# A change to a kernel

A Trainium2 kernel in raw Bass for eight cores. Each change is traced through the code before it is run; then its result is given, and at the end why.

## The inputs

From the reference program:

~~~python
D_MODEL = 1024
BATCH = 16
SEQ = 4096
DEPTH = 1
GRID_W = 64
CTX_LEN = 256
POOL_WIDTH = 512
POOL_WINDOWS = (2, 4, 8, 16)
POOL_GROUPS = len(POOL_WINDOWS)
POOL_GC = POOL_WIDTH // POOL_GROUPS
N_HEADS = 16
N_KV_HEADS = 4
GROUP = N_HEADS // N_KV_HEADS
HEAD_DIM = 64
ATTN_WIDTH = N_HEADS * HEAD_DIM
KV_WIDTH = N_KV_HEADS * HEAD_DIM
WINDOW = 128
Q_BLOCK = 128
ROPE_BASE = 10000.0
ROPE_AXIS_DIM = HEAD_DIM // 2
EPS = 1e-6
NEG_INF = -1e30
SPLITS = (POOL_WIDTH, POOL_WIDTH, ATTN_WIDTH, KV_WIDTH, KV_WIDTH, ATTN_WIDTH, 2 * D_MODEL)
IN_WIDTH = POOL_WIDTH * 2 + ATTN_WIDTH * 2 + KV_WIDTH * 2 + 2 * D_MODEL
K_OFF = 2 * POOL_WIDTH + ATTN_WIDTH
V_OFF = K_OFF + KV_WIDTH
kernel_name = "hybrid_pool_window_gqa_dit_block"
def setup_inputs(seed: int = 0) -> dict:
    key = jax.random.key(seed)
    ks = jax.random.split(key, 16)
    f32 = jnp.float32
    nrm = lambda k, shp, s: jax.random.normal(k, shp, f32) * s
    return {
        "x": nrm(ks[0], (BATCH, SEQ, D_MODEL), 1.0),
        "c": nrm(ks[1], (BATCH, D_MODEL), 1.0),
        "ctx": nrm(ks[2], (BATCH, CTX_LEN, D_MODEL), 1.0),
        "c_ctx": nrm(ks[3], (D_MODEL,), 1.0),
        "w_mod": nrm(ks[4], (DEPTH, D_MODEL, 3 * D_MODEL), 0.5 * D_MODEL ** -0.5),
        "b_mod": nrm(ks[5], (DEPTH, 3 * D_MODEL), 0.02),
        "norm_pre_g": 1.0 + nrm(ks[6], (DEPTH, D_MODEL), 0.05),
        "norm_post_g": 1.0 + nrm(ks[7], (DEPTH, D_MODEL), 0.05),
        "w_in": nrm(ks[8], (DEPTH, D_MODEL, IN_WIDTH), D_MODEL ** -0.5),
        "pool_w": nrm(ks[9], (DEPTH, POOL_GROUPS, POOL_GC, POOL_GC), POOL_GC ** -0.5),
        "pool_scale": 0.5 + nrm(ks[10], (DEPTH, POOL_WIDTH), 0.1),
        "sink": nrm(ks[11], (DEPTH, N_HEADS), 0.5),
        "w_branch_a": nrm(ks[12], (DEPTH, POOL_WIDTH, D_MODEL), POOL_WIDTH ** -0.5),
        "w_branch_b": nrm(ks[13], (DEPTH, ATTN_WIDTH, D_MODEL), ATTN_WIDTH ** -0.5),
        "w_out": nrm(ks[14], (DEPTH, D_MODEL, D_MODEL), D_MODEL ** -0.5),
    }
~~~

## The kernel

This version passes the check below. Parts that the changes do not touch are left out, as marked.

~~~python
import numpy as np
from contextlib import ExitStack
import concourse.bass as bass
import concourse.mybir as mybir
from concourse.ap import AP
from concourse.bass_utils import run_bass_kernel_spmd
F32 = mybir.dt.float32
BF16 = mybir.dt.bfloat16
AF = mybir.ActivationFunctionType
ALU = mybir.AluOpType
D = 1024
NCORES = 8
# ... lines 13 to 17 left out
POOL_WINDOWS = (2, 4, 8, 16)
# ... lines 19 to 63 left out
def build_program(L):
    NT = L // 128
    TT = BPC * NT
    NR, NV, NH, NS = 4, 3, 4, 4
# ... lines 68 to 75 left out
    wa_d = din("w_a", [128, 4096])
# ... lines 77 to 84 left out
    mask_d = din("mask", [128, 256])
# ... lines 86 to 88 left out
    def view(t, off, dims):
        a = t[:]
        return AP(a.tensor, a.offset + off, [[a.ap[0][0], 128]] + [list(d) for d in dims])
# ... lines 92 to 97 left out
    def bf_at(t, off, dims):
        a = t[:].bitcast(BF16)
        return AP(a.tensor, a.offset + off, [list(a.ap[0])] + [list(d) for d in dims])
    with es:
        S = {n: es.enter_context(nc.semaphore(n)) for n in SEMS}
        def sb(name, shape, dt):
            return es.enter_context(nc.sbuf_tensor("s_" + name, list(shape), dt))
        W = sb("W", [128, NWB, 8, 512], BF16)
        Wa = sb("Wa", [128, 4, D], BF16)
# ... lines 107 to 111 left out
        maskb = sb("maskb", [128, 2, 128], BF16)
# ... lines 113 to 115 left out
        gg = sb("gg", [128, D], F32)
# ... lines 117 to 119 left out
        xs_ = [sb(f"xt{i}", [128, D], F32) for i in range(2)]
        xr = sb("xr", [128, D], F32)
# ... lines 122 to 125 left out
        scr = [sb(f"scr{i}", [128, 512], F32) for i in range(NS)]
# ... lines 127 to 133 left out
        sA = sb("sA", [128, 4, 142], F32)
        sB = sb("sB", [128, 3, 140], F32)
        ttmp = sb("ttmp", [128, 512], BF16)
        Gb = sb("Gb", [128, D], BF16)
        Ga = sb("Ga", [128, 512], BF16)
        Tm = [sb(f"Tm{i}", [128, 512], BF16) for i in range(2)]
        PT = sb("PT", [128, 5, 4, 512], BF16)
# ... lines 141 to 144 left out
        mg = sb("mg", [128, D], BF16)
        mgT = sb("mgT", [128, 8, 128], BF16)
        small = sb("small", [128, 48], F32)
        pb = [es.enter_context(nc.psum_tensor(f"pb{i}", [128, 512], F32)) for i in range(8)]
        pbT = [t[:].bitcast(BF16) for t in pb]
        consts, cT, sinkb, edge0, sc, mT = [xr[:, a:b] for a, b in ((368, 512), (400, 432), (432, 448), (448, 512), (48, 304), (304, 368))]
        scv = view(xr, 48, [[32, 8], [1, 4]])
        cTv = view(xr, 400, [[4, 8], [1, 4]])
        CT = [hTc, ybT[:]]
        STAGE = [f32_at(PT, 2048, [[1, D]]), f32_at(PT, 3072, [[1, D]]), f32_at(Wa, 0, [[1, D]]), f32_at(Wa, 1024, [[1, D]])]
        WM = [f32_at(wmf[0], 0, [[512, 8], [1, 512]]), f32_at(wmf[1], 0, [[512, 8], [1, 512]]),
              f32_at(W, 7 * 2048, [[512, 8], [1, 512]]), f32_at(W, 9 * 2048, [[512, 8], [1, 512]])]
        WM += [WM[1], WM[3]]
        grow, gout = xr[:, 512:1024], xr[:, 48:304]
        XSB = [xsb[:], bf_at(ub, 0, [[1, D]])]
# ... lines 160 to 165 stand in the diff
            return YA[t] if t in YA else ya[:]
        def rope_at(t, x, n):
            if t in (1, 2):
                return f32_at(mgT, (t - 1) * 256 + x * 128, [[0, n], [1, 128]])
            return f32_at(ropet, x * 128, [[0, n], [1, 128]])
        def xpv(off, g0, ng, n):
            return view(xp, g0 * XW + off, [[XW, ng], [1, n]])
        def khalf(t, h):
            return ((t + 1 - h) % NV) * 256 + 64 * h
# ... lines 175 to 183 stand in the diff
            return 3 if t in (1, TT - 1) and rd == 0 else BA[rd]
        def bq(t, i):
            return [1, 4][i] if t == 0 else BQ[i]
        OWN, CTX0, NEAR, FAR, CTX1 = range(5)
        def ends(t):
            return t % NT == 0, t % NT == NT - 1
        def pl_cnt(t):
            return 4 * (t + 1) + sum(4 for u in range(t + 1) if u % NT in (0, NT - 1))
# ... lines 192 to 203 left out
        def pe_program(pe):
            def tok(out, h, blk, c0, n):
                for k in range(8):
                    ins = pe.matmul(out=out, lhsT=h[:, k, :], rhs=W[:, blk, k, c0:c0 + n], start=(k == 0), stop=(k == 7))
                return ins
            def feat(bank, h, blk, nch, first=None):
                for c in range(nch):
                    for k in range(8):
                        if first is not None and c == 0:
                            pe.wait_ge(S["md_dn"], first + k + 1)
                        ins = pe.matmul(out=bank[:, c * 128:(c + 1) * 128], lhsT=W[:, blk, k, c * 128:(c + 1) * 128], rhs=h[:, k, :], start=(k == 0), stop=(k == 7))
                return ins
            def turn(out, src, ks=range(8)):
                for k in ks:
                    ins = pe.transpose(out=out[:, k * 128:(k + 1) * 128], in_=src[:, k * 128:(k + 1) * 128], identity=ident[:])
                return ins
            def mod_mm(blk, ks=range(8)):
                c0 = 128 if blk == 5 else 0
                bank = pb[BMOD[blk] if blk < 4 else BGATE]
                for k in ks:
                    for j in range(4):
                        ins = pe.matmul(out=bank[32 * j:32 * j + 32, c0:c0 + 128], lhsT=sc[:, k * 32:(k + 1) * 32], rhs=WM[blk][:, k, j * 128:(j + 1) * 128],
                                        start=(k == 0), stop=(k == 7))
                return ins
            def fin(blk):
                pe.wait_ge(S["row_dn"], blk + 1)
                pe.matmul(out=pb[BFIN[blk]][:, blk * 16:(blk + 1) * 16], lhsT=scr[blk % 2][:, 0:128], rhs=view(sel, 0, [[1, 16]]),
                          start=True, stop=True).then_inc(S["fin_mm"], 1)
            def turn_front(n):
                pe.wait_ge(S["n_sc"], n + 1)
# ... lines 234 to 241 stand in the diff
                    ins.then_inc(S["fold_mm"], 1)
            def ctx_kv(i, j):
                pe.wait_ge(S["mdc_dn"], 8 * (i + 1))
                h = CT[j]
                bank = pb[BCTX[i]]
                feat(bank, h, 0, 2)
                tok(bank[:, 256:512], h, 0, 256, 256).then_inc(S["ctx_mm"], 1)
            def kv(t):
                h = hT[t % NH]
                if t > 1:
                    pe.wait_ge(S["md_dn"], 8 * (t + 1))
# ... lines 253 to 255 left out
            def xa(t):
                feat(pb[bxa(t)], hT[t % NH], 1, 4).then_inc(S["xa_mm"], 1)
            def q(t, i):
                feat(pb[bq(t, i)], hT[t % NH], 2 + i, 4).then_inc(S["q_mm"], 1)
            def gb(t, i):
                tok(pb[BGB[i]][:], hT[t % NH], 4 + i, 0, 512).then_inc(S["gb_mm"], 1)
            def ga(t):
                feat(pb[BGA], hT[t % NH], 6, 4).then_inc(S["ga_mm"], 1)
            def gm(t, i):
                tok(pb[BGM[i]][:], hT[t % NH], 7 + i, 0, 512).then_inc(S["gm_mm"], 1)
            def A(t, rd):
                if rd == 0:
                    pe.wait_ge(S["ya_dn"], t + 1)
                for k in range(4):
                    ins = pe.matmul(out=pb[ba(t, rd)][:], lhsT=ya_of(t)[:, k * 128:(k + 1) * 128], rhs=Wa[:, k, rd * 512:(rd + 1) * 512], start=(k == 0), stop=(k == 3))
                ins.then_inc(S["A_mm"], 1)
            def B(t, rd):
# ... lines 273 to 276 left out
                for k in range(8):
                    ins = pe.matmul(out=pb[BB[rd]][:], lhsT=ybT_of(t)[:, k, :], rhs=Wb[:, k, rd * 512:(rd + 1) * 512], start=(k == 0), stop=(k == 7))
                ins.then_inc(S["B_mm"], 1)
            def out(t, nb, bank, src):
                for k in range(8):
                    ins = pe.matmul(out=pb[bank][:], lhsT=src[:, k, :], rhs=Wo[:, k, nb * 512:(nb + 1) * 512], start=(k == 0), stop=(k == 7))
                ins.then_inc(S["o_mm"], 1)
            def scores(p, v):
# ... lines 285 to 288 left out
                for x in range(2):
                    for g in range(4):
# ... lines 291 to 296 left out
                        if halves:
                            for h, (ko, qo, dims, n) in enumerate(halves):
                                ins = pe.matmul(out=bank[64 * h:64 * h + 64, 0:n], lhsT=pview(kTp, 32 * g, 32, ko + x * 128, [[1, 64]]),
                                                rhs=pview(qq, 32 * g, 32, x * 512 + qo, dims), start=(x == 0), stop=(x == 1))
                        else:
# ... lines 302 to 307 left out
                            ins = pe.matmul(out=bank[:], lhsT=lk, rhs=pview(qq, 32 * g, 32, x * 512, [[1, 512]]), start=(x == 0), stop=(x == 1))
                        if x == 1:
                            ins.then_inc(S["sc_mm"], 1)
            def pv(p, g):
# ... lines 312 to 316 left out
                for r in range(4):
                    for v in range(5):
                        ins = pe.matmul(out=bank[:, r * 128:r * 128 + 65], lhsT=PT[:, v, g, r * 128:(r + 1) * 128], rhs=vals[v], start=(v == 0), stop=(v == 4))
# ... lines 320 to 355 left out
            def gate_alone(t, b0):
# ... lines 357 to 360 left out
                if t:
                    pe.wait_ge(S["gA_dn"], 2 * t)
# ... lines 363 to 372 left out
            for p in range(TT):
                gt = gate_tile(p)
                G, O, P, N2 = p >= 2, p >= 3, p + 1 < TT, p + 2 < TT
                if p == 0:
                    pe.wait_ge(S["q_mul"], 2)
                    pe.wait_ge(S["md_dn"], 16)
                    pe.wait_ge(S["ctx_cp"], 2)
                else:
                    pe.wait_ge(S["yb_dn"], 4 * p)
                    if p >= 3:
                        pe.wait_ge(S["gm_th"], 4 * gated(p))
# ... lines 384 to 393 stand in the diff
                pe.wait_ge(S["k_cmb"], 4 * (p + 1))
                scores(p, OWN)
                if P:
                    if p == 0:
                        pe.wait_ge(S["q_mul"], 4)
                    elif p >= 3:
                        pe.wait_ge(S["gB_dn"], 2 * gated(p))
                    kv(p + 1)
                if p:
                    pe.wait_ge(S["ga_dn"], p)
                if G:
# ... lines 405 to 410 stand in the diff
                    pe.wait_ge(S["gb_dn"], 2 * p + 2)
                if p == 3:
                    pe.wait_ge(S["gA_dn"], 4)
                pe.wait_ge(S["ex_dn"], 20 * p + 2)
                scores(p, CTX0)
                if G:
                    pe.wait_ge(S["ex_dn"], 20 * p + 3)
                    if p == 2:
                        pe.wait_ge(S["wa_ld"], 16)
                    A(gt, 0)
                if O:
                    if p - 2 < FRONT - 1:
                        pe.wait_ge(S["mgT_cp"], p - 1)
                    else:
                        pe.wait_ge(S["mgT_tr"], 16 * (p - 2 - FRONT + 2))
                    pe.wait_ge(S["ex_dn"], 20 * p + 4)
                    out(p - 2, 0, BO[0], mgT)
                    if P:
                        pe.wait_ge(S["v_cp"], p + 2)
# ... lines 430 to 458 stand in the diff
                    if p == 2:
                        pe.wait_ge(S["w8_ld"], 16)
                    gm(gt, 1)
                if O:
                    pe.wait_ge(S["o_gn"], 2 * (p - 2) + 2)
                elif P:
                    pe.wait_ge(S["v_cp"], p + 2)
# ... lines 466 to 484 stand in the diff
                    pe.wait_ge(S["gm_th"], 4 * gt + 2)
                pe.wait_ge(S["ex_dn"], 20 * p + 14)
                scores(p, CTX1)
                pe.wait_ge(S["ex_dn"], 20 * p + 16)
                if G:
                    if p == 2:
                        pe.wait_ge(S["wb_ld"], 16)
                    B(gt, 0)
                    if p == 2:
                        pe.wait_ge(S["w9_ld"], 16)
                    gm(gt, 2)
                    if P:
                        pe.wait_ge(S["q_mul"], 4 * (p + 1) + 2)
                    A(gt, 1)
# ... lines 499 to 515 stand in the diff
                pv(p, 1)
                if G:
                    if p == 2:
                        pe.wait_ge(S["w10_ld"], 16)
                    gm(gt, 3)
                if p == 0:
                    pe.wait_ge(S["ex_dn"], 20)
                    ctx_kv(3, 1)
# ... lines 524 to 529 left out
                if G:
                    B(gt, 1)
                if N2 and p + 2 <= FRONT:
                    pe.wait_ge(S["n_sc"], p + 7)
                    pe.wait_ge(S["yb_dn"], 4 * p + 2)
                    turn(pbT[BTX], xsb).then_inc(S["trx_mm"], 1)
                if G:
# ... lines 537 to 553 stand in the diff
                if P:
                    if G:
                        pe.wait_ge(S["gA_dn"], 2 * gt + 2)
                    elif p == 0:
                        pe.wait_ge(S["gb_dn"], 2)
# ... lines 559 to 575 stand in the diff
            pe.wait_ge(S["mg_dn"], 2 * t + 1)
            turn(pbT[0], mg, range(4)).then_inc(S["tmg_mm"], 1)
            pe.wait_ge(S["mgT_tr"], 16 * (t - 1 - FRONT + 2))
            out(t - 1, 0, 3, mgT)
            out(t - 1, 1, 1, mgT)
            pe.wait_ge(S["mg_dn"], 2 * t + 2)
            pe.wait_ge(S["mgT_cp"], 3)
            turn(pbT[0], mg, range(4, 8)).then_inc(S["tmg_mm"], 1)
            pe.wait_ge(S["mgT_cp"], 4)
            out(t, 0, 5, hT[TT % NH])
            out(t, 1, 6, hT[TT % NH])
        def act_program(act):
            def n_sq(n, src):
                c = slot(n)
                if 1 <= n < 6:
                    act.wait_ge(S["n_sq"], n)
                act.activation(out=Gb[:] if n < 6 else xsb[:], in_=src, func=AF.Square, accum_out=small[:, c:c + 1]).then_inc(S["n_sq"], 1)
            def n_sc(n, src):
                c = slot(n)
                act.wait_ge(S["n_rs"], n + 1)
# ... lines 596 to 598 left out
            def ctx_kv(i, b, j):
                act.wait_ge(S["ctx_mm"], i + 1)
                act.activation(out=vc[b][:, j, :, 0:64], in_=view(pb[BCTX[i]], 256, [[64, 4], [1, 64]]), func=AF.Copy).then_inc(S["ctx_cp"], 1)
                act.activation(out=kTc[b][:, :, j * 128:(j + 1) * 128], in_=view(pb[BCTX[i]], 0, [[128, 2], [1, 128]]), func=AF.Copy).then_inc(S["ctx_cp"], 1)
            def v(t):
                if t == 0:
                    act.wait_ge(S["k_mul"], 1)
                else:
                    act.wait_ge(S["kv_mm"], t + 1)
                act.activation(out=Vr[t % NV][:, :, 0:64], in_=view(pb[bkv(t)], 256, [[64, 4], [1, 64]]), func=AF.Copy).then_inc(S["v_cp"], 1)
            def xa(t):
                act.wait_ge(S["xa_mm"], t + 1)
                if t >= 4:
                    act.wait_ge(S["pl_op"], pl_cnt(t - 3))
                act.activation(out=xpv(8 + (t % NR) * 128, 0, 4, 128), in_=view(pb[bxa(t)], 0, [[128, 4], [1, 128]]), func=AF.Copy).then_inc(S["xp_cp"], 1)
# ... lines 614 to 623 left out
            def gb(t, i):
                act.wait_ge(S["gb_mm"], 2 * t + i + 1)
                if i == 1:
                    act.wait_ge(S["gb_dn"], 2 * t + 1)
                elif t >= 1:
                    act.wait_ge(S["ga_dn"], t)
                tanh(ttmp[:], BGB[i]).then_inc(S["gb_th"], 1)
# ... lines 631 to 637 left out
            def o_sq(t, nb, bank):
                act.wait_ge(S["o_mm"], 2 * t + nb + 1)
                if nb == 0:
                    act.wait_ge(S["gb_dn"], 2 * min(max(t, 1) + 2, TT - 1) + 2)
                    if t >= 1:
                        act.wait_ge(S["o_st"], t)
                act.wait_ge(S["o_sq"], 2 * t + nb) if t or nb else None
                act.activation(out=ttmp[:], in_=pb[bank][:], func=AF.Square, accum_out=small[:, 3 + nb:4 + nb]).then_inc(S["o_sq"], 1)
# ... lines 646 to 661 left out
            n_sc(3, STAGE[1])
            ctx_kv(0, 0, 0)
            act.activation(out=esink[:], in_=sinkb, func=AF.Exp).then_inc(S["es_dn"], 1)
            act.wait_ge(S["st4_ld"], 16)
            n_sq(4, xs_[0][:])
            act.wait_ge(S["st5_ld"], 16)
            n_sq(5, xs_[1][:])
            ctx_kv(1, 0, 1)
            for p in range(TT):
                gt = gate_tile(p)
                G, O, P, N2 = p >= 2, p >= 3, p + 1 < TT, p + 2 < TT
# ... lines 673 to 693 stand in the diff
                ex(p, FAR)
                if N2:
                    t = p + 2
                    act.wait_ge(S["x0_ld"] if t % 2 == 0 else S["x1_ld"], 16 * (t // 2))
                    if t - 1 > FRONT:
                        act.wait_ge(S["hT_tr"], 16 * (t - 1 - FRONT))
                    elif t > 2:
# ... lines 701 to 716 stand in the diff
                act.wait_ge(S["ga_mm"], p + 1)
                act.wait_ge(S["gb_dn"], 2 * p + 2)
                if O:
                    act.wait_ge(S["o_sq"], 2 * (p - 1))
                tanh(ttmp[:], BGA).then_inc(S["ga_th"], 1)
                if P:
                    act.wait_ge(S["ga_dn"], p + 1)
                    gb(p + 1, 0)
                if p == 2:
# ... lines 726 to 741 stand in the diff
            act.wait_ge(S["tmg_mm"], 3)
            act.activation(out=view(hT[TT % NH], 0, [[1, 512]]), in_=pbT[0][:, 0:512], func=AF.Copy).then_inc(S["mgT_cp"], 1)
            act.wait_ge(S["ga_dn"], TT)
            o_sq(t - 1, 0, 3)
            act.wait_ge(S["tmg_mm"], 4)
            act.activation(out=view(hT[TT % NH], 512, [[1, 512]]), in_=pbT[0][:, 512:1024], func=AF.Copy).then_inc(S["mgT_cp"], 1)
            o_sq(t - 1, 1, 1)
            o_sq(t, 0, 5)
            o_sq(t, 1, 6)
        def dve_program(dve):
            def n_ss(n):
                c = slot(n)
                dve.wait_ge(S["n_sq"], n + 1)
                dve.tensor_scalar_add(out=small[:, c + 1:c + 2], in0=small[:, c:c + 1], scalar1=float(D * EPS)).then_inc(S["n_ss"], 1)
            def row(blk):
# ... lines 757 to 759 left out
                dve.tensor_copy(out=scr[blk % 2][:, 0:128], in_=pb[BMOD[blk]][:, 0:128]).then_inc(S["row_dn"], 1)
# ... lines 761 to 766 left out
            def modulate(dst, src, j, sem, ks=range(8)):
                for k in ks:
                    dve.tensor_scalar(out=dst[:, k, :], in0=src(k), scalar1=gs[:, k * 4 + j:k * 4 + j + 1], scalar2=sh[:, k * 4 + j:k * 4 + j + 1],
                                      op0=ALU.mult, op1=ALU.add).then_inc(S[sem], 1)
# ... lines 771 to 778 left out
            def fold_cp(ks):
                for k in ks:
                    dve.wait_ge(S["fold_mm"], k + 1)
                    dve.tensor_copy(out=W[:, 1, k, :], in_=pb[BFOLD[k]][:]).then_inc(S["foldV_cp"], 1)
# ... lines 783 to 796 left out
                dve.tensor_tensor(out=view(s, 256, [[128, 2], [1, 128]]), in0=view(bank, 128, [[-128, 2], [1, 128]]), in1=rope_at(t, 1, 2), op=ALU.mult).then_inc(S["k_mul"], 1)
            def qmul(t, bank, s, x):
                dve.tensor_tensor(out=view(s, 0, [[128, 4], [1, 128]]), in0=view(pb[bank], 0, [[128, 4], [1, 128]]), in1=rope_at(t, x, 4), op=ALU.mult).then_inc(S["q_mul"], 1)
            def q0(t):
                dve.wait_ge(S["q_mm"], 2 * t + 1)
                if t >= 4:
                    dve.wait_ge(S["mg_dn"], 2 * (t - 2))
                qmul(t, bq(t, 0), scr[0], 0)
                dve.wait_ge(S["k_cmb"], 4 * (t + 1))
                qmul(t, bq(t, 0), scr[1], 1)
            def q1(t):
                dve.wait_ge(S["q_mm"], 2 * t + 2)
                if t >= 4:
                    dve.wait_ge(S["o_ev"], 2 * (t - 2))
                qmul(t, bq(t, 1), scr[2], 1)
                qmul(t, bq(t, 1), scr[3], 0)
# ... lines 813 to 843 left out
            def gA(t, rd):
                dve.wait_ge(S["A_mm"], 2 * t + rd + 1)
                dve.wait_ge(S["gm_th"], 4 * t + 2 * rd + 1)
                if rd:
                    dve.wait_ge(S["q_cmb"], 2 * min(max(t, 1) + 3, TT))
                elif t:
                    dve.wait_ge(S["mg_dn"], 2 * t)
                gate(0, ba(t, rd), scr[3] if rd else ub).then_inc(S["gA_dn"], 1)
            def gB(t, rd):
                dve.wait_ge(S["B_mm"], 2 * t + rd + 1)
                dve.wait_ge(S["gm_th"], 4 * t + 2 * rd + 2)
                if rd == 0:
                    dve.wait_ge(S["q_cmb"], min(2 * max(t, 1) + 5, 2 * TT))
                gate(1, BB[rd], scr[0] if rd == 0 else scr[2]).then_inc(S["gB_dn"], 1)
            def gain(t, nb, bank, s):
                dve.wait_ge(S["o_sq"], 2 * t + nb + 1)
                if t % NT == 0 and nb == 0:
                    dve.wait_ge(S["gg_ld"], 16 * (t // NT + 1))
                if t < TT - 1 and nb == 0:
                    dve.wait_ge(S["q_cmb"], 2 * min(max(t, 1) + 3, TT))
                if t >= 1 and nb == 0:
                    dve.wait_ge(S["mg_dn"], 2 * t)
                dve.tensor_tensor(out=s[:], in0=pb[bank][:], in1=gg[:, nb * 512:(nb + 1) * 512], op=ALU.mult).then_inc(S["o_gn"], 1)
            def o_st(t):
                dve.wait_ge(S["o_sq"], 2 * t + 2)
                dve.scalar_tensor_tensor(out=small[:, 5:6], in0=small[:, 3:4], scalar=float(D * 16.0 * EPS), in1=small[:, 4:5], op0=ALU.add, op1=ALU.add).then_inc(S["o_st"], 1)
            def o_ev(t, nb, s, dst):
                dve.scalar_tensor_tensor(out=dst[:, nb * 512:(nb + 1) * 512], in0=s[:], scalar=small[:, 6:7], in1=dst[:, nb * 512:(nb + 1) * 512],
                                         op0=ALU.mult, op1=ALU.add).then_inc(S["o_ev"], 1)
            def pv(p, g):
# ... lines 874 to 876 left out
                dve.tensor_tensor(out=small[:, dn:dn + 4], in0=view(ob, 64, [[128, 4]]), in1=esink[:, 4 * g:4 * g + 4], op=ALU.add).then_inc(S["den_dn"], 1)
# ... lines 878 to 880 left out
                for r in range(4):
                    co = (4 * g + r) * 64
                    ins = dve.scalar_tensor_tensor(out=yb[:, co:co + 64], in0=ob[:, r * 128:r * 128 + 64], scalar=small[:, rc + r:rc + r + 1], in1=Gb[:, co:co + 64],
                                                   op0=ALU.mult, op1=ALU.mult)
                ins.then_inc(S["yb_dn"], 1)
            def silu(dst, bank):
                return dve.scalar_tensor_tensor(out=dst, in0=ttmp[:], scalar=1.0, in1=pb[bank][:], op0=ALU.add, op1=ALU.mult)
            def gb(t, i):
                dve.wait_ge(S["gb_th"], 2 * t + i + 1)
# ... lines 890 to 895 stand in the diff
                dve.tensor_tensor(out=gout, in0=pb[BGATE][:, 0:256], in1=grow[:, 0:256], op=ALU.add).then_inc(S["gt_dn"], 1)
                dve.wait_ge(S["gt_dn"], 1)
                dve.scalar_tensor_tensor(out=gout, in0=gout, scalar=32.0, in1=grow[:, 256:512], op0=ALU.mult, op1=ALU.mult).then_inc(S["gt_dn"], 1)
            dve.wait_ge(S["sc_th"], 1)
            dve.scalar_tensor_tensor(out=scv, in0=scv, scalar=1.0, in1=cTv, op0=ALU.add, op1=ALU.mult).then_inc(S["sc_dn"], 1)
# ... lines 901 to 913 left out
            dve.scalar_tensor_tensor(out=view(gs, 0, [[4, 8], [1, 4]]), in0=view(xr, 304 + 32, [[4, 8], [1, 4]]), scalar=1.0,
                                     in1=view(xr, 392, [[1, 8], [0, 4]]), op0=ALU.add, op1=ALU.mult).then_inc(S["end_dn"], 1)
# ... lines 916 to 927 left out
            for g in range(4):
                ins = dve.scalar_tensor_tensor(out=mg[:, g * 128:(g + 1) * 128], in0=gg[:, 512 + g * 128:640 + g * 128], scalar=-1.0 / POOL_WINDOWS[g],
                                               in1=gg[:, g * 128:(g + 1) * 128], op0=ALU.mult, op1=ALU.mult)
            ins.then_inc(S["wp_dn"], 1)
            mod_front(3, 1)
            q1(0)
            n_ss(4)
            n_ss(5)
            for p in range(TT):
                gt = gate_tile(p)
                G, O, P, N2 = p >= 2, p >= 3, p + 1 < TT, p + 2 < TT
                if P:
                    kmul(p + 1)
# ... lines 941 to 949 stand in the diff
                    gain(p - 2, 0, BO[0], scr[2])
                    gain(p - 2, 1, BO[1], scr[3])
                    o_st(p - 2)
                for hh in range(2):
                    dve.wait_ge(S["ex_dn"], 20 * p + 10 + 2 * hh)
                    if p == 0 and hh == 0:
                        dve.wait_ge(S["mk_ld"], 16)
                    mask(NEAR, hh, 0, 0, 0, 128)
                if O:
                    dve.wait_ge(S["o_rs"], p - 1)
                    dve.wait_ge(S["xr_ld"], 16 * (p - 1))
                    o_ev(p - 2, 0, scr[2], xr)
                    o_ev(p - 2, 1, scr[3], xr)
                for hh in range(2):
                    dve.wait_ge(S["ex_dn"], 20 * p + 14 + 2 * hh)
# ... lines 965 to 988 stand in the diff
                elif p > FRONT:
                    dve.wait_ge(S["ybT_tr"], 16 * (p - FRONT))
                else:
# ... lines 992 to 995 left out
                if G:
                    gB(gt, 1)
# ... lines 998 to 1000 left out
                if N2 and p + 2 > FRONT:
                    h = hT[(p + 2) % NH]
                    src = lambda k: h[:, k, :]
                    if p > 2:
                        dve.wait_ge(S["hT_tr"], 16 * (p + 2 - FRONT))
                elif N2:
                    h = hT[(p + 2) % NH]
                    src = lambda k: pbT[BTX][:, k * 128:(k + 1) * 128]
                    dve.wait_ge(S["trx_mm"], p + 1)
# ... lines 1010 to 1018 stand in the diff
                    gb(p + 1, 0)
                if p < FRONT:
                    dve.wait_ge(S["tyb_mm"], p + 1)
                    if p == 1:
                        dve.wait_ge(S["n_sc"], 8)
# ... lines 1024 to 1057 stand in the diff
            gA(t, 1)
            gB(t, 1)
            gain(t - 1, 0, 3, scr[1])
            dve.wait_ge(S["mg_dn"], 2 * t + 1)
            gain(t - 1, 1, 1, scr[0])
            o_st(t - 1)
            dve.wait_ge(S["mg_dn"], 2 * TT)
            gain(t, 0, 5, scr[2])
            dve.wait_ge(S["o_rs"], t)
            dve.wait_ge(S["xr_ld"], 16 * t)
            o_ev(t - 1, 0, scr[1], xr)
# ... lines 1069 to 1071 left out
            dve.wait_ge(S["o_rs"], TT)
# ... lines 1073 to 1075 left out
        def pool_program(pool):
            def cast(dst, src, sem):
                pool.dma_start(out=dst, in_=src).then_inc(S[sem], 16)
            def load(dst, src, sem):
                pool.dma_start(out=dst, in_=src).then_inc(S[sem], 16)
            def load_w(blk):
                cast(view(W, blk * 4096, [[1, 4096]]), win_d[blk], f"w{blk}_ld")
            def n_rs(n):
                c = slot(n)
                pool.wait_ge(S["n_ss"], n + 1)
                pool.tensor_tensor(out=small[:, c + 2:c + 3], in0=small[:, c + 1:c + 2], in1=mh[:], op=ALU.pow).then_inc(S["n_rs"], 1)
            def o_rs(t):
                pool.wait_ge(S["o_st"], t + 1)
                pool.tensor_tensor(out=small[:, 6:7], in0=small[:, 5:6], in1=mh[:], op=ALU.pow).then_inc(S["o_rs"], 1)
            def kcomb(t):
# ... lines 1091 to 1129 left out
            def merge(t, rd):
                pool.wait_ge(S["gB_dn"], 2 * t + rd + 1)
                if rd == 0 and t >= FRONT:
                    pool.wait_ge(S["mgT_tr"], 16 * (t - 1 - FRONT + 2))
                elif rd == 0 and t >= 1:
                    pool.wait_ge(S["tmg_mm"], t)
                pool.tensor_tensor(out=mg[:, rd * 512:(rd + 1) * 512], in0=(scr[3] if rd else ub)[:], in1=(scr[2] if rd else scr[0])[:], op=ALU.add).then_inc(S["mg_dn"], 1)
            def sums(p):
# ... lines 1138 to 1151 left out
                pool.tensor_tensor(out=av(0, 4, 0, 142), in0=xpv(o - 8, 0, 4, 142), in1=xpv(o - 7, 0, 4, 142), op=ALU.add).then_inc(S["pl_op"], 1)
                pool.wait_ge(S["pl_op"], n + 1)
                pool.tensor_tensor(out=bv(1, 3, 0, 140), in0=av(1, 3, 0, 140), in1=av(1, 3, 2, 140), op=ALU.add).then_inc(S["pl_op"], 1)
                pool.wait_ge(S["pl_op"], n + 2)
                pool.tensor_tensor(out=av(2, 2, 0, 136), in0=bv(2, 2, 0, 136), in1=bv(2, 2, 4, 136), op=ALU.add).then_inc(S["pl_op"], 1)
                pool.wait_ge(S["pl_op"], n + 3)
                pool.tensor_tensor(out=bv(3, 1, 0, 128), in0=av(3, 1, 0, 128), in1=av(3, 1, 8, 128), op=ALU.add).then_inc(S["pl_op"], 1)
# ... lines 1159 to 1165 left out
                        pool.tensor_tensor(out=ends_at[g], in0=ends_at[g], in1=view(edge, ((0 if first else 1) * 4 + g) * 8, [[8, 1], [1, 8]]), op=ALU.mult).then_inc(S["pl_op"], 1)
# ... lines 1167 to 1181 left out
            pool.tensor_copy(out=view(edge, 0, [[1, 64]]), in_=edge0).then_inc(S["ed_dn"], 1)
            n_rs(0)
            pool.wait_ge(S["wm3_ld"], 16)
            load_w(0)
            for j in range(2):
                load(STAGE[2 + j], ctx_d[0, j * 128:(j + 1) * 128, :], f"st{2 + j}_ld")
            load_w(2)
            load(STAGE[1], x_d[0, 128:256, :], "st1_ld")
            load_w(3)
            for j in range(2):
# ... lines 1192 to 1205 stand in the diff
            xedge(0)
            qcomb(0)
# ... lines 1208 to 1213 stand in the diff
                if P:
# ... lines 1215 to 1220 stand in the diff
                    n_rs(p + 6)
                if P:
# ... lines 1223 to 1246 stand in the diff
            o_rs(TT - 1)
        def sp_program(sp):
            def ld(dst, src, sem):
                sp.dma_start(out=dst, in_=src).then_inc(S[sem], 16)
            def x_at(t):
                return x_d[t // NT, (t % NT) * 128:(t % NT + 1) * 128, :]
            def load_x(t):
                ld(xs_[t % 2][:], x_at(t), "x0_ld" if t % 2 == 0 else "x1_ld")
            ld(consts, const_d, "c_ld")
            ld(view(wmf[0], 0, [[1, 4096]]), wmod_d[0], "wm0_ld")
            ld(view(wmf[1], 0, [[1, 4096]]), wmod_d[1], "wm1_ld")
# ... lines 1258 to 1265 left out
            sp.wait_ge(S["n_sc"], 5)
# ... lines 1267 to 1269 left out
            for p in range(TT):
                O, N2 = p >= 3, p + 2 < TT
# ... lines 1272 to 1386 left out
    for core in range(NCORES):
# ... lines 1388 to 1405 left out
~~~

## The check

Each version is built for the chip and then run in the instruction-level simulator with its race detector on. The run must end, and the outputs must be finite and agree with the reference within bounds. A version can fail by a data race, a semaphore race, a deadlock, NaN or inf, wrong values, a read of memory that it has not written, or a refusal by the build. The simulator fills memory that was never written with NaN and refuses most reads of bytes that still belong to an earlier tile.

## Change 1, to the kernel above

~~~diff
--- before.py
+++ after.py
@@ -160,6 +160,9 @@
         FOLD = bf_at(W, 8 * 4096, [[1, 4096]])
         YBT = {0: bf_at(gg, 0, [[128, 8], [1, 128]]), 1: bf_at(xs_[1], 0, [[128, 8], [1, 128]])}
         YA = {0: bf_at(gg, 1024, [[1, 512]]), 1: bf_at(xs_[1], 1024, [[1, 512]])}
+        GA0 = bf_at(gg, 1536, [[1, 512]])
+        def ga_of(t):
+            return Ga[:] if t else GA0
         def ybT_of(t):
             return YBT[t] if t in YBT else ybT[:]
         def ya_of(t):
@@ -175,9 +178,9 @@
         SCB = [[0, 1, 2, 3], [6, 7, 0, 1], [5, 6, 7, 0], [3, 4, 5, 6], [1, 2, 3, 4]]
         BKV, BGM, BA, BO, BXA, BQ, BB, BPV, BGA, BGB = 4, [5, 2, 6, 2], [2, 7], [3, 4], 1, [7, 0], [5, 4], [0, 1, 3, 0], 5, [6, 7]
         BTX, BTY, BTM = 1, 3, 1
-        BMOD, BFIN, BTRF, BCTX, BFOLD, BGATE = [0, 1, 4, 7], [2, 5, 0, 2], [3, 6, 5, 3, 5, 3], [0, 7, 2, 4], [1, 4, 3, 1, 2, 1, 2, 1], 2
+        BMOD, BFIN, BTRF, BCTX, BFOLD, BGATE = [0, 1, 4, 7], [2, 5, 0, 2], [3, 6, 5, 3, 2, 1], [0, 7, 5, 4], [2, 3, 4, 2, 1, 5, 2, 4], 6
         def bxa(t):
-            return 2 if t == 1 else 5 if t == 0 else BXA
+            return (2, 4, 2)[t] if t < 3 else BXA
         def bkv(t):
             return 7 if t == 0 else BKV
         def ba(t, rd):
@@ -234,8 +237,8 @@
                 turn(pbT[BTRF[n]], XSB[n % 2]).then_inc(S["trf_mm"], 1)
             def fold(ks):
                 for k in ks:
-                    if k >= 3:
-                        pe.wait_ge(S["foldV_cp"], k - 1 if k in (5, 6, 7) else k - 2)
+                    if k == 3:
+                        pe.wait_ge(S["foldV_cp"], 1)
                     for g in range(4):
                         ins = pe.matmul(out=pb[BFOLD[k]][:, g * 128:(g + 1) * 128], lhsT=FOLD[:, g * 1024 + k * 128:g * 1024 + (k + 1) * 128], rhs=mg[:, g * 128:(g + 1) * 128],
                                         start=True, stop=True)
@@ -384,10 +387,10 @@
                     if p <= FRONT:
                         pe.wait_ge(S["ybT_cp"], p)
                     if p == 3:
-                        pe.wait_ge(S["mgT_cp"], 2)
+                        pe.wait_ge(S["gA_dn"], 3)
                         pe.wait_ge(S["o_gn"], 2)
                     if p == 2:
-                        pe.wait_ge(S["gt_dn"], 1)
+                        pe.wait_ge(S["xp_cp"], 3)
                     if p <= 2:
                         pe.wait_ge(S["md_dn"], 8 * (p + 2))
                 pe.wait_ge(S["q_cmb"], 2 * (p + 1))
@@ -405,6 +408,10 @@
                     if p == 2:
                         pe.wait_ge(S["w7_ld"], 16)
                     gm(gt, 0)
+                if p == 3:
+                    pe.wait_ge(S["mg_dn"], 4)
+                    pe.wait_ge(S["ex_dn"], 20 * p + 4)
+                    turn(pbT[3], mg).then_inc(S["tmg_mm"], 1)
                 if p == 0:
                     pe.wait_ge(S["ctx_cp"], 4)
                 else:
@@ -430,29 +437,30 @@
                         pe.wait_ge(S["k_mul"], p + 2)
                     out(p - 2, 1, BO[1], mgT)
                 if p == 0:
-                    pe.wait_ge(S["mdc_dn"], 16)
+                    pe.wait_ge(S["ex_dn"], 3)
                     turn_front(4)
-                    pe.wait_ge(S["ex_dn"], 4)
-                    pe.wait_ge(S["mdc_dn"], 24)
-                    turn_front(5)
+                if p == 1:
+                    pe.wait_ge(S["xw_ld"], 16)
+                    pe.wait_ge(S["wp_dn"], 1)
+                    pe.wait_ge(S["ex_dn"], 20 * p + 4)
+                    pe.wait_ge(S["v_cp"], 3)
+                    pe.wait_ge(S["k_mul"], 3)
+                    fold(range(3))
                 if P:
                     pe.wait_ge(S["k_cmb"], 4 * (p + 1) + 2)
                 if G:
                     pe.wait_ge(S["gm_th"], 4 * gt + 1)
                 pe.wait_ge(S["ex_dn"], 20 * p + 7)
                 scores(p, NEAR)
-                if P and p:
+                if P and p >= 2:
                     pe.wait_ge(S["ex_dn"], 20 * p + 8)
                     xa(p + 1)
                 if p == 0:
-                    ctx_kv(2, 0)
-                    pe.wait_ge(S["xw_ld"], 16)
-                    pe.wait_ge(S["wp_dn"], 1)
                     pe.wait_ge(S["ex_dn"], 8)
-                    pe.wait_ge(S["v_cp"], 2)
-                    pe.wait_ge(S["k_mul"], 2)
-                    pe.wait_ge(S["mdc_dn"], 32)
-                    fold(range(3))
+                    turn_front(5)
+                if p == 1:
+                    pe.wait_ge(S["ex_dn"], 20 * p + 8)
+                    fold(range(3, 5))
                     pe.wait_ge(S["foldV_cp"], 3)
                 if G:
                     pe.wait_ge(S["gA_dn"], 2 * gt + 1)
@@ -466,19 +474,15 @@
                     pe.wait_ge(S["k_mul"], p + 2)
                 pe.wait_ge(S["ex_dn"], 20 * p + 10)
                 scores(p, FAR)
-                if p == 0:
-                    pe.wait_ge(S["ctx_cp"], 6)
-                    fold(range(3, 5))
                 if P:
                     pe.wait_ge(S["ex_dn"], 20 * p + 11)
                     q(p + 1, 0)
-                    if p == 0:
-                        fold(range(5, 7))
                     pe.wait_ge(S["ex_dn"], 20 * p + 12)
                     q(p + 1, 1)
                     if p == 0:
-                        fold(range(7, 8))
-                        pe.wait_ge(S["foldV_cp"], 8)
+                        pe.wait_ge(S["mdc_dn"], 32)
+                    elif p == 1:
+                        pe.wait_ge(S["foldV_cp"], 5)
                     else:
                         pe.wait_ge(S["xp_cp"], p + 2)
                 if G:
@@ -499,17 +503,17 @@
                 if P:
                     pe.wait_ge(S["q_mul"], 4 * (p + 1) + 4)
                 if p == 0:
-                    xa(0)
+                    ctx_kv(2, 0)
                     pe.wait_ge(S["w4_ld"], 16)
                     gb(0, 0)
-                    pe.wait_ge(S["ex_dn"], 18)
-                    xa(1)
                     pe.wait_ge(S["w5_ld"], 16)
                     gb(0, 1)
                 if p == 1:
-                    pe.wait_ge(S["ex_dn"], 20 * p + 18)
+                    fold(range(5, 6))
                     pe.wait_ge(S["wm4_ld"], 16)
                     mod_mm(4).then_inc(S["gate_mm"], 1)
+                    pe.wait_ge(S["ex_dn"], 20 * p + 20)
+                    fold(range(6, 8))
                 pe.wait_ge(S["msk_dn"], 6 * (p + 1))
                 pe.wait_ge(S["va_dn"], 2 * (p + 1))
                 pv(p, 0)
@@ -537,17 +541,26 @@
                     pe.wait_ge(S["gB_dn"], 2 * gt + 1)
                 if p == 0:
                     pe.wait_ge(S["w6_ld"], 16)
-                    pe.wait_ge(S["xp_cp"], 1)
+                    pe.wait_ge(S["ctx_cp"], 6)
+                if p == 1:
+                    pe.wait_ge(S["foldV_cp"], 8)
+                    xa(0)
+                    xa(1)
                 ga(p)
                 if P:
                     if G:
                         pe.wait_ge(S["gm_th"], 4 * gt + 3)
                     elif p == 0:
                         pe.wait_ge(S["gb_dn"], 1)
+                    else:
+                        pe.wait_ge(S["gt_dn"], 1)
                     gb(p + 1, 0)
                 if p < FRONT:
                     pe.wait_ge(S["yb_dn"], 4 * (p + 1))
                     turn(pbT[BTY], yb).then_inc(S["tyb_mm"], 1)
+                if p == 1:
+                    pe.wait_ge(S["xp_cp"], 1)
+                    xa(2)
                 if p == 2:
                     pe.wait_ge(S["mg_dn"], 2)
                     turn(pbT[BTM], mg).then_inc(S["tmg_mm"], 1)
@@ -559,17 +572,14 @@
                     gb(p + 1, 1)
                 if p == 2:
                     pe.wait_ge(S["yb_dn"], 4 * 3)
+                    pe.wait_ge(S["wo_ld"], 16)
+                    pe.wait_ge(S["mgT_cp"], 1)
+                    out(0, 0, 0, mgT)
+                    out(0, 1, 1, mgT)
                     pe.wait_ge(S["ga_dn"], 3)
                     pe.wait_ge(S["ybT_cp"], 3)
                     pe.wait_ge(S["gb_dn"], 2 * 4)
                     gate_alone(1, 3)
-                    pe.wait_ge(S["wo_ld"], 16)
-                    pe.wait_ge(S["mgT_cp"], 1)
-                    pe.wait_ge(S["gA_dn"], 3)
-                    out(0, 0, 3, mgT)
-                    out(0, 1, 1, mgT)
-                    pe.wait_ge(S["mg_dn"], 4)
-                    turn(pbT[0], mg).then_inc(S["tmg_mm"], 1)
             t = TT - 1
             pe.wait_ge(S["ga_dn"], TT)
             gate_alone(t, TT)
@@ -673,21 +683,23 @@
                 if p:
                     act.wait_ge(S["pv_mm"], 4 * p)
                 ex(p, OWN)
+                if P:
+                    v(p + 1)
                 if p == 0:
                     n_sc(4, xs_[0][:])
                     n_sc(5, xs_[1][:])
-                if P:
-                    v(p + 1)
                 if G:
                     gm(gt, 0)
+                if p == 3:
+                    act.wait_ge(S["tmg_mm"], 2)
+                    act.wait_ge(S["o_mm"], 2)
+                    act.activation(out=view(mgT, 0, [[1, 1024]]), in_=pbT[3], func=AF.Copy).then_inc(S["mgT_cp"], 1)
                 ex(p, CTX0)
                 if O:
                     o_sq(p - 2, 0, BO[0])
                     o_sq(p - 2, 1, BO[1])
                 ex(p, NEAR)
-                if p == 0:
-                    ctx_kv(2, 1, 0)
-                if P and p:
+                if P and p >= 2:
                     xa(p + 1)
                 if G:
                     gm(gt, 1)
@@ -701,16 +713,21 @@
                         act.wait_ge(S["trx_mm"], t - 2)
                     else:
                         act.wait_ge(S["trf_mm"], 6)
-                    n_sq(t + 4, xs_[t % 2][:])
+                    if p:
+                        n_sq(t + 4, xs_[t % 2][:])
                 ex(p, CTX1)
+                if p == 0:
+                    ctx_kv(2, 1, 0)
+                    gb(0, 0)
+                    n_sq(6, xs_[0][:])
+                    gb(0, 1)
                 if N2:
                     n_sc(p + 6, xs_[p % 2][:])
                 if p == 0:
+                    ctx_kv(3, 1, 1)
+                if p == 1:
                     xa(0)
-                    gb(0, 0)
                     xa(1)
-                    gb(0, 1)
-                    ctx_kv(3, 1, 1)
                 if G:
                     gm(gt, 2)
                     gm(gt, 3)
@@ -726,16 +743,15 @@
                     act.wait_ge(S["tmg_mm"], 1)
                     act.wait_ge(S["q_mul"], 12)
                     act.activation(out=view(mgT, 0, [[1, 1024]]), in_=pbT[BTM], func=AF.Copy).then_inc(S["mgT_cp"], 1)
+                if p == 1:
+                    xa(2)
                 if P:
                     gb(p + 1, 1)
                 if p == 2:
+                    o_sq(0, 0, 0)
+                    o_sq(0, 1, 1)
                     for i in range(4):
                         gm(1, i)
-                    o_sq(0, 0, 3)
-                    o_sq(0, 1, 1)
-                    act.wait_ge(S["tmg_mm"], 2)
-                    act.wait_ge(S["o_mm"], 2)
-                    act.activation(out=view(mgT, 0, [[1, 1024]]), in_=pbT[0], func=AF.Copy).then_inc(S["mgT_cp"], 1)
             t = TT - 1
             for i in range(4):
                 gm(t, i)
@@ -890,6 +906,19 @@
                 if t >= 1:
                     dve.wait_ge(S["yb_dn"], 4 * (t - 1) + 2 * (i + 1))
                 silu(Gb[:, i * 512:(i + 1) * 512], BGB[i]).then_inc(S["gb_dn"], 1)
+            def pooled(t):
+                dve.wait_ge(S["pl_op"], pl_cnt(t))
+                if t >= 3:
+                    dve.wait_ge(S["A_mm"], 2 * t)
+                yp = ya_of(t)
+                sums = [view(sA, 7, [[1, 128]]), view(sB, 6, [[1, 128]]), view(sA, 2 * 142 + 4, [[1, 128]]), view(sB, 2 * 140, [[1, 128]])]
+                for g in range(4):
+                    ins = dve.scalar_tensor_tensor(out=yp[:, g * 128:(g + 1) * 128], in0=xpv(8 + (t % NR) * 128, g, 1, 128), scalar=float(POOL_WINDOWS[g]), in1=sums[g],
+                                                   op0=ALU.mult, op1=ALU.subtract)
+                ins.then_inc(S["ya_p"], 1)
+                dve.wait_ge(S["ya_p"], t + 1)
+                dve.wait_ge(S["ga_dn"], t + 1)
+                dve.tensor_tensor(out=yp, in0=yp, in1=ga_of(t), op=ALU.mult).then_inc(S["ya_dn"], 1)
             def gate_row():
                 dve.wait_ge(S["gate_mm"], 2)
                 dve.wait_ge(S["gr_ld"], 16)
@@ -941,9 +970,14 @@
                 if p == 0:
                     mod_ctx(4, 2, 0)
                     mod_ctx(5, 3, 1)
-                    fold_cp(range(3))
                 else:
+                    if p == 1:
+                        fold_cp(range(3))
+                    elif p == 2:
+                        pooled(0)
                     V_edges(p)
+                    if p == 1:
+                        fold_cp(range(3, 5))
                 if G:
                     gA(gt, 0)
                 if O:
@@ -965,24 +999,24 @@
                     mask(FAR, hh, 64, 0, 192, 64)
                     dve.wait_ge(S["msk_dn"], 6 * p + 3 + 2 * hh)
                     mask(FAR, hh, 0, 0, 128, 64)
+                if P:
+                    q0(p + 1)
+                if N2 and p:
+                    n_ss(p + 6)
+                if P:
+                    q1(p + 1)
+                if p == 1:
+                    fold_cp(range(5, 8))
                 if p == 0:
-                    fold_cp(range(3, 5))
-                if P:
-                    q0(p + 1)
-                if p == 0:
-                    fold_cp(range(5, 7))
-                if N2:
-                    n_ss(p + 6)
-                if P:
-                    q1(p + 1)
-                if p == 0:
-                    fold_cp(range(7, 8))
                     V_edges(0)
                     gb(0, 0)
+                    n_ss(6)
                     gb(0, 1)
                 if G:
                     gB(gt, 0)
                     gA(gt, 1)
+                if p == 2:
+                    pooled(1)
                 if p == 0:
                     dve.wait_ge(S["es_dn"], 1)
                     dve.wait_ge(S["ctx_mm"], 3)
@@ -1010,9 +1044,9 @@
                 if N2 and p != 2:
                     modulate(h, src, j, "md_dn", range(4))
                 dve.wait_ge(S["ga_th"], p + 1)
-                if p:
+                if p >= 2:
                     dve.wait_ge(S["ya_dn"], p)
-                silu(Ga[:], BGA).then_inc(S["ga_dn"], 1)
+                silu(ga_of(p), BGA).then_inc(S["ga_dn"], 1)
                 if N2 and p != 2:
                     modulate(h, src, j, "md_dn", range(4, 8))
                 if P:
@@ -1024,34 +1058,25 @@
                     dve.tensor_copy(out=AP(ybT_of(p).tensor, ybT_of(p).offset, [list(ybT_of(p).ap[0]), [1, 1024]]), in_=pbT[BTY]).then_inc(S["ybT_cp"], 1)
                 if P:
                     gb(p + 1, 1)
-                dve.wait_ge(S["pl_op"], pl_cnt(p))
-                if p >= 3:
-                    dve.wait_ge(S["A_mm"], 2 * p)
-                yp = ya_of(p)
-                sums = [view(sA, 7, [[1, 128]]), view(sB, 6, [[1, 128]]), view(sA, 2 * 142 + 4, [[1, 128]]), view(sB, 2 * 140, [[1, 128]])]
-                for g in range(4):
-                    ins = dve.scalar_tensor_tensor(out=yp[:, g * 128:(g + 1) * 128], in0=xpv(8 + (p % NR) * 128, g, 1, 128), scalar=float(POOL_WINDOWS[g]), in1=sums[g],
-                                                   op0=ALU.mult, op1=ALU.subtract)
-                ins.then_inc(S["ya_p"], 1)
-                dve.wait_ge(S["ya_p"], p + 1)
-                dve.wait_ge(S["ga_dn"], p + 1)
-                dve.tensor_tensor(out=yp, in0=yp, in1=Ga[:], op=ALU.mult).then_inc(S["ya_dn"], 1)
+                if p >= 2:
+                    pooled(p)
                 if p == 2:
+                    dve.wait_ge(S["mg_dn"], 2)
+                    gain(0, 0, 0, scr[2])
+                    gain(0, 1, 1, scr[3])
+                    o_st(0)
                     gA(1, 0)
                     dve.wait_ge(S["hT_tr"], 16)
                     modulate(h, src, j, "md_dn", range(4))
-                    gB(1, 0)
-                    gA(1, 1)
-                    modulate(h, src, j, "md_dn", range(4, 8))
-                    gB(1, 1)
-                    dve.wait_ge(S["mg_dn"], 4)
-                    gain(0, 0, 3, scr[2])
-                    gain(0, 1, 1, scr[3])
-                    o_st(0)
                     dve.wait_ge(S["o_rs"], 1)
                     dve.wait_ge(S["xr_ld"], 16)
                     o_ev(0, 0, scr[2], xr)
                     o_ev(0, 1, scr[3], xr)
+                    gB(1, 0)
+                    dve.wait_ge(S["o_ev"], 2)
+                    gA(1, 1)
+                    modulate(h, src, j, "md_dn", range(4, 8))
+                    gB(1, 1)
             t = TT - 1
             gA(t, 0)
             gB(t, 0)
@@ -1192,14 +1217,14 @@
                 load(xs_[j][:], ctx_d[1, j * 128:(j + 1) * 128, :], f"st{4 + j}_ld")
             n_rs(1)
             n_rs(2)
+            load_w(4)
+            cast(view(maskb, 0, [[1, 256]]), mask_d, "mk_ld")
+            load_w(5)
+            kcomb(0)
+            n_rs(3)
+            load_w(6)
             pool.wait_ge(S["mod_mm"], 3)
             cast(FOLD, wxa_d, "xw_ld")
-            cast(view(maskb, 0, [[1, 256]]), mask_d, "mk_ld")
-            load_w(4)
-            kcomb(0)
-            n_rs(3)
-            load_w(5)
-            load_w(6)
             load(view(wmf[1], 0, [[1, 4096]]), wmod_d[4], "wm4_ld")
             pool.wait_ge(S["mod_mm"], 4)
             load(f32_at(W, 9 * 2048, [[1, 4096]]), wmod_d[5], "wm5_ld")
@@ -1208,6 +1233,8 @@
             n_rs(4)
             n_rs(5)
             load_w(7)
+            pool.wait_ge(S["n_sc"], 3)
+            cast(view(Wa, 0, [[1, 4096]]), wa_d, "wa_ld")
             for p in range(TT):
                 gt = gate_tile(p)
                 G, O, P, N2 = p >= 2, p >= 3, p + 1 < TT, p + 2 < TT
@@ -1215,6 +1242,8 @@
                     kcomb(p + 1)
                 if O:
                     o_rs(p - 2)
+                if p == 2:
+                    sums(1)
                 if P:
                     xedge(p + 1)
                 if N2:
@@ -1223,24 +1252,23 @@
                     qcomb(p + 1)
                 if G:
                     merge(gt, 0)
-                if p == 0:
+                if p == 1:
                     pool.wait_ge(S["fold_mm"], 8)
                     load_w(8)
-                    pool.wait_ge(S["n_sc"], 3)
-                    cast(view(Wa, 0, [[1, 4096]]), wa_d, "wa_ld")
                     cast(bf_at(wmf[0], 0, [[1, 8192]]), wb_d, "wb_ld")
-                sums(p)
-                if G:
-                    merge(gt, 1)
-                if p == 1:
                     pool.wait_ge(S["gate_mm"], 2)
                     load_w(9)
                     load_w(10)
                     cast(bf_at(wmf[1], 0, [[1, 8192]]), wout_d, "wo_ld")
+                    sums(0)
+                elif p >= 2:
+                    sums(p)
+                if G:
+                    merge(gt, 1)
                 if p == 2:
+                    o_rs(0)
                     merge(1, 0)
                     merge(1, 1)
-                    o_rs(0)
             merge(TT - 1, 0)
             merge(TT - 1, 1)
             o_rs(TT - 2)
~~~

### Trace

1. Hunks in order.
- GA0: third bf16 slice of `gg`.
- Banks: BTRF[4,5]=2,1; BCTX[2]=5; BFOLD; BGATE=6; xa 0–2 on 2,4,2.
- fold keeps one wait, `k == 3`.
- p=2,3 entry waits change.
- The second mg transpose moves to bank 3 in p=3.
- fold, xa(0..2) move from p=0 to p=1; ctx_kv(2) moves after CTX1.
- out(0) moves before gate_alone, to banks 0,1.
- ACT: v before n_sc; xa, ctx_kv, n_sq(6) and the mgT copy move.
- DVE: `pooled` is split out; fold_cp, n_ss(6) and the p=2 tail are reordered.
- Pool: loads reordered, sums(0) at p=1, sums(1) early in p=2, o_rs(0) before merge(1,·).

2. GA0 space and lifetime. `gg` is 1024 fp32, or 2048 bf16: YBT[0] 0–1023, YA[0] 1024–1535, GA0 1536–2047. It fits. The earlier reader, the product into `mg`, and the writer `silu(ga_of(p), BGA)` are both on DVE, in program order. GA0 is read in pooled(0) after ga_dn≥1; A(0,0) waits ya_dn 1. The reload of gg is in left-out SP lines; YA[0] is consumed by A after GA0's last read.

3. Does Ga lose a guard at p=1? `if p >= 2: wait ya_dn p` now skips p=1. Tile 0 uses GA0, so Ga is first written at p=1 by tile 1. At p=2 the wait is ya_dn 2, set by pooled(1) earlier in the same DVE iteration. Closed.

4. Context transposes at p=0. turn_front(4) writes bank 2 after ex 3 (OWN g2, bank 2). turn_front(5) writes bank 1 after ex 8 (CTX0 g3, bank 1). CTX1 takes banks 1–4 after mdc_dn 32, so both DVE reads are over. ctx_kv(2) writes bank 5 after ex 16, FAR's banks 3–6 being read. ga(0), also bank 5, waits ctx_cp 6. gb(0,0) on bank 6 follows ex 16; gb(0,1) on bank 7 follows q_mul 8. Each bank has its line.

5. Does n_sq(6) overwrite xsb early? Its junk output is xsb, which turn_front(4) reads. `act.wait_ge(S["trf_mm"], 6)` still precedes it. ACT goes ctx_kv(2), gb(0,0), n_sq(6), gb(0,1); DVE goes gb(0,0), n_ss(6), gb(0,1). They interleave without a cycle. Pool stands at n_rs(6) before qcomb(1), but PE needs q_cmb 4 only at p=1.

6. fold at p=1.
- k=0..2 write banks 2,3,4 after ex 24 (OWN 0–3), v_cp 3 and k_mul 3 (kv(2), bank 4).
- k=3 reuses bank 2 after foldV_cp 1; k=4 uses bank 1 after ex 28.
- FAR's banks 3,4 follow foldV_cp 3; CTX1's 1–4 follow foldV_cp 5.
- k=5 uses bank 5 after ex 36 (FAR).
- k=6,7 use 2 and 4 after ex 40, with copies 0..4 finished by foldV_cp 5.

The thinner wait in `fold` is thus replaced outside it. DVE copies 0–2, V_edges, 3–4, masks, q0, q1, 5–7, matching the PE order: fold 5 follows q_mul 12.

7. Bank 6 for the gate. mod_mm(4) follows ex 36; FAR g3 had bank 6. gb(1,0) was consumed before pv(0) gave yb_dn 4. The next writer, gb(2,0), waits gt_dn 1. gate_row's call is in left-out lines; the printed DVE lines from the `ga_th` wait to the end of the iteration do not hold it, so it falls earlier or in an earlier iteration, and gate_mm 2 comes from PE before gb(2,0). No cycle appears.

8. xa. xa(0) and xa(1) follow foldV_cp 8, so W block 1 is complete; xa(2) reuses bank 2 after xp_cp 1. At p=2 `wait xp_cp 3` frees banks 2 and 4 for OWN and kv(3). Can ACT stall? PE's second trx transpose needs n_sc 8, issued before ACT's xa(0). xedge(2) precedes n_rs(7) on Pool, and its body is left out. If it waited xp_cp 3 it would stall ACT; the ring has NR=4, so wrap work belongs to t=3 and t=4, and nothing printed gives t=2 such a wait.

9. Pool at p=1: qcomb(2) comes first, then fold_mm 8, gate_mm 2, sums(0). PE needs nothing later from Pool until k_cmb 16. mg is overwritten by merge(0,0) only after Pool itself passed fold_mm 8. `wa_ld` keeps its n_sc 3 guard for STAGE[2] and STAGE[3].

10. pooled counts. pl_cnt(0)=8, pl_cnt(1)=12, pl_cnt(2)=16. Pool p=2: sums(1), then qcomb(3), merge(0,0), sums(2). DVE: pooled(0), …, gB(0,0), gA(0,1), pooled(1), …, pooled(2). sums' waits are left out; an overwrite of sA/sB must await ya_p, and in either order pooled(0) precedes anything needing sums(1). gB(0,0) needs q_cmb 7, issued before merge(0,0). No cycle.

11. p=2 tail. out(0) uses banks 0,1 after yb_dn 12, and mgT_cp 1 ends the read of bank 1. gain(0) writes scr[2], scr[3] after mg_dn 2, the last merge reading them. o_sq(0) waits gb_dn 8, produced by gb(3,1) before pooled(2). gA(1,0) writes ub; o_ev waits o_rs 1, which Pool now issues before merge(1,0). Had merge(1,0) stayed first, gB(1,0) behind o_ev would block; the move closes that. gA(1,1) overwrites scr[3] after o_ev 2.

12. p=3. OWN takes banks 0–3: o_gn 2 frees 0 and 1 (gain follows o_sq), gA_dn 3 frees bank 3 (ba(1,0)=3), gm_th frees bank 2. turn(pbT[3], mg) waits mg_dn 4 and ex 64 (OWN g3). ACT copies after tmg_mm 2 and o_mm 2; out(1,0) on bank 3 waits mgT_cp 2. merge(2,0)'s tmg_mm guard still precedes the overwrite of mg. PE's CTX0 does not wait on the copy, so ACT and PE advance.

13. Weighing: every new bank sharing has a printed wait, and the tail orders agree across PE, ACT, DVE and Pool. The riskiest new access is bank 3 at p=3, closed by `ex_dn 20 * p + 4` before and mgT_cp 2 after. Residual doubt lies in the left-out bodies of xedge, sums and the gg reload. The forecast is a pass.

Verdict before the run: it passes the check (chance of passing: 77 in 100).

### Result

The version passed the check.

## Why change 1 passed

A near version failed with a data race:

~~~text
RaceCondition: Single-core race (core 0)
WRITE(s_scr3) without proper synchronization with prior op READ(s_scr3) which is DVE instruction #267, but this WRITE is only synchronized with DVE instructions through #261.
Prior Instruction I-6812 : DVE TensorScalarPtr out=[dt.float32@s_xr_set+512:[[1024, 128], [1, 512]]] in=[dt.float32@s_scr3_set:[[512, 128], [1, 512]], dt.float32@s_small_set+6:[[48, 128], [1, 1]], dt.float32@s_xr_set+512:[[1024, 128], [1, 512]]] op0=AluOpType.mult reverse0=False op1=AluOpType.add reverse1=False apply_transpose=False is_tensor_scalar_addr=False is_scalar_tensor_tensor=True is_tensor_tensor_scan=False negate_second_output=False  update:S[o_ev]++1
[cut]
~~~

From that version to this one:

~~~diff
--- before.py
+++ after.py
@@ -1074,4 +1074,5 @@
                     o_ev(0, 1, scr[3], xr)
                     gB(1, 0)
+                    dve.wait_ge(S["o_ev"], 2)
                     gA(1, 1)
                     modulate(h, src, j, "md_dn", range(4, 8))
~~~

The tightest place is the reordered `p == 2` tail on DVE. `o_ev(0, 1, scr[3], xr)` now comes before `gA(1, 1)`, which writes `scr[3]`. The line that holds it is `dve.wait_ge(S["o_ev"], 2)`: the two `o_ev(0, ·)` calls bring that semaphore to 2.

Without the line, the printed lines of `gA(1, 1)` wait only for `A_mm` 4, `gm_th` 7 and `q_cmb` 8, none of which the `o_ev` read raises. The near version lacks exactly that line. I-6812, a DVE read of `s_scr3` that adds into `s_xr` at 512 and increments `o_ev`, fits `o_ev(0, 1, scr[3], xr)`. The later WRITE is cut from the message, but the one line that repairs the race stands directly before `gA(1, 1)`, the next call after that read to take `scr[3]`.

The deciding rule comes from the message: a write is ordered only as far as DVE instruction #261, and queue position does not cover #267. In the passing kernel before the change, `gA(1, 1)` came first and `gain(0, …)` waited for `mg_dn` 4, so this pair stood the other way round.

The same wait also stands before `gB(1, 1)`, which rewrites `scr[2]`, read by `o_ev(0, 0, scr[2], xr)`.

On a chip. No chip run of this version is shown, and a pass in the simulator leaves that open.

The trace in hindsight. The forecast was right. Step 11 decided it: "gA(1,1) overwrites scr[3] after o_ev 2" is the line the near version lacks.

Step 9 is false in "PE needs nothing later from Pool until k_cmb 16": at `p = 2`, `4 * (p + 1) + 2` makes PE wait for 14 before `scores(p, NEAR)`. Step 7's "consumed before pv(0) gave yb_dn 4" is false as well: at `p = 0` DVE calls `gb(p + 1, 0)` directly before its wait for `tyb_mm` 1, which needs `yb_dn` 4, so every `pv(0, ·)` comes first. The printed guard is `gb_dn` `2 * p + 2`, 4 at `p = 1`, before CTX0 writes bank 6.

Step 1 is false in "xa(0..2) move from p=0 to p=1": `xa(2)` already stood in `p = 1`, as `xa(p + 1)` after NEAR, and only moved later there. Step 2 rests GA0 on DVE program order, which this detector does not count; the printed cover is `ga_th` 1, which ACT raises only after `gb_dn` 2, a later DVE count than the product into `mg`.

Steps 7, 8 and 10 also lean on the unprinted `gate_row` call, `xedge` and `sums`, and step 12 on unprinted `FRONT` and `gated`. The result settles those doubts for the simulator.

To carry over. When a reorder puts the last read of a scratch tile ahead of a rewrite by the same engine, check that a semaphore wait covering that read, or an explicit drain of that engine, stands between the read and the rewrite; this detector does not count VectorE queue order.
